# A change to a kernel

A Trainium2 kernel in raw Bass. Each change is traced through the code before it is run; then its result is given, and at the end why.

## The inputs

From the reference program:

~~~python
D_MODEL = 2048
BATCH = 1
SEQ = 256
DEPTH = 1
DEC_BATCH = 8
DEC_SEQ = 4
PAST_LEN = 2048
PAGE_SIZE = 128
MIX_A = D_MODEL // 2
MIX_B = D_MODEL - MIX_A
A_HEAD = 64
A_HEADS = MIX_A // A_HEAD
A_DECAY_RANK = 64
A_ICL_RANK = 64
A_GATE_RANK = 128
A_GN_EPS = A_HEAD * 1e-5
B_HEADS = 4
B_DV = MIX_B // B_HEADS
B_DQK = B_DV // 2
B_CONV = 4
B_CHUNK = 64
PEER_HEADS = 8
PEER_NKEYS = 128
PEER_NEXP = PEER_NKEYS * PEER_NKEYS
PEER_DKEY = 256
PEER_TOPK = 16
PEER_BLOCK = 128
NORM_EPS = 1e-6
A_SHIFT_COLS = 3 * MIX_A + A_DECAY_RANK + A_ICL_RANK + A_GATE_RANK
B_QK_COLS = 2 * B_HEADS * B_DQK
B_REST_COLS = 2 * MIX_B + 2 * B_HEADS
N_IN = A_SHIFT_COLS + B_QK_COLS + B_REST_COLS
A_SPLITS = (MIX_A, 2 * MIX_A, 3 * MIX_A, 3 * MIX_A + A_DECAY_RANK, 3 * MIX_A + A_DECAY_RANK + A_ICL_RANK)
B_SPLITS = (MIX_B, 2 * MIX_B, 2 * MIX_B + B_HEADS)
kernel_name = 'hybrid_rwkv7_mlstm_peer_step'
~~~

The reference program's inputs, by name, type and shape:

~~~text
x_prompt: float32 [1, 256, 2048]
x_sample: float32 [8, 4, 2048]
c_prompt: float32 [1, 2048]
c_sample: float32 [8, 2048]
state_rwkv_shift: float32 [1, 8, 3328]
state_rwkv_wkv: float32 [1, 8, 16, 64, 64]
state_mlstm_conv: float32 [1, 8, 3, 1024]
state_mlstm_C: float32 [1, 8, 4, 128, 256]
state_mlstm_n: float32 [1, 8, 4, 128]
state_mlstm_m: float32 [1, 8, 4]
w_ada: float32 [1, 2048, 12288]
b_ada: float32 [1, 12288]
norm_mix_g: float32 [1, 2048]
w_in: float32 [1, 2048, 6408]
a_mu: float32 [1, 3328]
a_w0: float32 [1, 1024]
a_w2: float32 [1, 64, 1024]
a_a0: float32 [1, 1024]
a_a2: float32 [1, 64, 1024]
a_g2: float32 [1, 128, 1024]
a_kk: float32 [1, 1024]
a_ka: float32 [1, 1024]
a_rk: float32 [1, 16, 64]
a_lnw: float32 [1, 1024]
a_lnb: float32 [1, 1024]
b_conv_w: float32 [1, 4, 1024]
b_conv_b: float32 [1, 1024]
b_ig_bias: float32 [1, 4]
b_fg_bias: float32 [1, 4]
b_norm_g: float32 [1, 1024]
w_out: float32 [1, 2048, 2048]
norm_ffn_g: float32 [1, 2048]
peer_wq: float32 [1, 2048, 2048]
peer_keys: float32 [1, 2, 8, 128, 128]
peer_u: float32 [1, 16384, 2048]
peer_v: float32 [1, 16384, 2048]
w_ada_final: float32 [2048, 4096]
b_ada_final: float32 [4096]
norm_final_g: float32 [2048]
~~~

## The kernel

This version passes the check below. Parts that the changes do not touch are left out, as marked.

~~~python
import math
from contextlib import ExitStack
import numpy as np
import concourse.bass as bass
from concourse import mybir
F32 = mybir.dt.float32
F32R = mybir.dt.float32r
U32 = mybir.dt.uint32
ALU = mybir.AluOpType
ACT = mybir.ActivationFunctionType
AX = mybir.AxisListType
P = 128
D = 2048
KT = D // P
TP, NB, TS = 256, 8, 4
SM = NB * TS
N = TP + SM
NS = NB + 1
# ... lines 19 to 21 left out
SHIFT = 3 * MIX + 256
AT = SHIFT // P
BH, DQK, DV = 4, 128, 256
# ... lines 25 to 29 left out
PH, NK, TOPK = 8, 128, 16
# ... lines 31 to 42 left out
PRM, PRM_N = columns([
# ... lines 44 to 49 left out
M_MODS = M_CST0 + CST0_N
# ... lines 51 to 62 left out
QUARTER = NK // 4
# ... lines 64 to 66 left out
M_ACTS = M_H2HI + KT * N
M_VACT = M_ACTS + 2 * QUARTER * N
M_PICKT = M_VACT + 8 * N
M_X1 = 45200
M_HOT = M_X1 + KT * N
GATE_TOKENS = 12
HOT_TOKENS = GATE_TOKENS // 3
# ... lines 74 to 76 left out
M_TMP = M_HOT + 3 * HOT_TOKENS * 2 * NK
# ... lines 78 to 132 left out
    def link(self, ins):
        self.n = self.n + 1
        ins.then_inc(self.sem, 1)
        self.eng.wait_ge(self.sem, self.n)
def build(nc, T):
    ctx = ExitStack()
    with ctx:
        kept = ctx.enter_context(nc.sbuf_tensor("kept", [P, M_BASE], F32))
        staged = ctx.enter_context(nc.sbuf_tensor("staged", [P, ARENA - M_BASE], F32))
        ps = [ctx.enter_context(nc.psum_tensor(f"bank{i}", [P, 512], F32)) for i in range(8)]
        sems = {}
        def S(name):
            if name not in sems:
                sems[name] = ctx.enter_context(nc.semaphore(name))
            return sems[name]
        def words(at, *dims, rows=P, first=0):
            mem, at = (kept, at) if at < M_BASE else (staged, at - M_BASE)
            v = mem[first:first + rows, at:at + math.prod(dims)]
            if len(dims) > 1:
                names = "abcd"[:len(dims)]
                v = v.rearrange(f"p ({' '.join(names)}) -> p {' '.join(names)}", **dict(zip(names[1:], dims[1:])))
            return v
# ... lines 155 to 158 left out
        def prm(name, i=None, n=1, rows=P, first=0):
            at, size = PRM[name]
            return words(M_PRM + at + (i or 0), n if i is not None else size, rows=rows, first=first)
        def aux(name, *dims, rows=P):
            return words(M_AUX + AUX[name][0], *(dims or (AUX[name][1],)), rows=rows)
        def over(v, axis, n):
            v = v.unsqueeze(axis)
            return v.broadcast_to([n if i == axis else d for i, d in enumerate(v.shape)])
        ident, ones, iota = cst0("ident"), cst0("ones"), cst0("iota")
        blk = cst1("blk")
        mods = words(M_MODS, 8, KT, NS)
        SH_A, SC_A, G_A, SH_C, SC_C, G_C, SH_F, SC_F = range(8)
# ... lines 171 to 300 left out
        best = words(M_VACT + 9 * PH * TOPK, 3, PH, TOPK)
# ... lines 302 to 308 left out
        xo = x1
        ysq = words(M_ACTS, KT, N)
        yn = words(M_ACTS + KT * N, KT, N)
        rms3 = words(M_ACTS + 2 * KT * N, 2, N)
        gain3 = words(M_ACTS + 2 * KT * N + 2 * N, KT, NS)
# ... lines 314 to 322 left out
        ring_lo = parts("ring_lo", M_RING, RING_SLOTS, D)
        hi_front = [parts("hi_front0", q5, D), parts("hi_front1", M_ADAS, D)]
        hi_peer = parts("hi_peer", M_HI2, 2, D)
        h_hi, h_lo = parts("h_hi", q5 + D, KT, N), parts("h_lo", M_H, KT, N)
        assert q5 + D + KT * N <= za
# ... lines 328 to 331 left out
        def samp(v):
            names = " ".join("xyz"[:len(v.shape) - 2])
            return v[..., TP:N].rearrange(f"p {names} (b t) -> p {names} b t", t=TS)
# ... lines 335 to 341 left out
        SEG = QUARTER
        segments = [("u", 0), ("u", 1), ("v", 0), ("u", 2), ("v", 1), ("u", 3), ("v", 2), ("v", 3)]
        n_end = n_p + len(segments) * SEG
# ... lines 345 to 350 left out
        def acts_split_n(n):
            s = (n - n_p) // SEG
            return SEG * sum(what == "v" for what, _ in segments[:s]) + (n - n_p) % SEG
        def hi_slot(n):
            return hi_front[n % 2] if n < n_ada1 else hi_peer[:, n % 2]
# ... lines 356 to 362 stand in the diff
        HI_ORDER = [0, 1, 2, 4] + [kt for b in range(3, KT - 3, 2) for kt in (b, b + 3)] + [13, 15]
        def xn_made(kt):
            return XN_ORDER.index(kt) + 1
        def h2_high(kt):
            at = HI_ORDER.index(kt)
# ... lines 368 to 371 left out
        def head_rows(f, n=8):
            return slice(64 + 32 * (f // 4), 64 + 32 * (f // 4) + n)
        PART = [slice(64 * e, 64 * e + 64) for e in range(2)]
        QUAD = [slice(32 * e, 32 * e + 32) for e in range(4)]
# ... lines 376 to 387 left out
        ada_order = [SC_A, SH_A, G_A, SH_C, SC_C, G_C, SH_F, SC_F]
# ... lines 389 to 399 left out
        def _(sp):
            def load(n, src, i=0, wait=True):
                if wait:
                    sp.wait_ge(used, i * RING_SLOTS + (n - RING_SLOTS + 1))
                sp.dma_start(ring[n % RING_SLOTS], src).then_inc(landed[n % RING_SLOTS], 16)
            def ada(j):
                part = ada_order[j]
                w, at = (T["w_ada"], part * D) if part < 6 else (T["w_adaf"], (part - 6) * D)
                for b in range(4):
                    for q in range(4):
                        n = ada_tile(j, b) + q
                        src = w[q * 512:(q + 1) * 512, at + b * 512:at + (b + 1) * 512]
                        if n >= RING_SLOTS:
                            sp.wait_ge(used, n - RING_SLOTS + 1)
                        sp.dma_start(ring[n % RING_SLOTS].rearrange("p (k c) -> p k c", k=4),
                                     src.rearrange("(k p) c -> p k c", p=P)).then_inc(landed[n % RING_SLOTS], 16)
            def tiles(n, src, count, at=0):
                with sp.Fori(0, count // RING_SLOTS) as i:
                    for j in range(RING_SLOTS):
                        load(n + j, src[bass.ds(i * RING_SLOTS + (at + j), 1)].rearrange("o p c -> (o p) c"), i)
            def load_gates(q, i, slot):
                sp.wait_ge(S("gates_applied"), i * 2 + (8 * (q - 1) + slot + 1))
                at = bass.ds(i * (2 * CHUNK * QUARTER) + slot * CHUNK * QUARTER, CHUNK * QUARTER)
                sp.dma_start(gates_in[slot], gates_dram[q - 1][:, at]).then_inc(S(f"gates_in{slot}"), 16)
            for j in range(2):
                ada(j)
            tiles(n_z, T["w_in"], 24, AT)
            tiles(n_z + 24, T["w_in"], 24)
            for j in range(2):
                load(n_z + 48 + j, T["w_in"][24 + j])
            for j in range(2, 8):
                ada(j)
            tiles(n_wo, T["w_out"], KT)
            tiles(n_q, T["w_q"], KT)
            v_dram = T["peer_v"].rearrange("(a b) d -> b a d", b=NK)
            for s, (what, q) in enumerate(segments):
                n0 = n_p + s * SEG
                if s == 3:
                    for slot in range(2):
                        sp.wait_ge(S(f"gates_stored{slot}"), 16 * (2 * GATE_BODIES + 1))
                if what == "u" and q < 2:
                    tiles(n0, T["peer_u"], SEG, q * QUARTER)
                elif what == "u":
                    with sp.Fori(0, SEG // 8) as i:
                        for j in range(8):
                            load(n0 + j, T["peer_u"][bass.ds(i * 8 + (q * QUARTER + j), 1)].rearrange("o p c -> (o p) c"),
# ... lines 446 to 448 left out
                else:
                    for half in range(2):
                        with sp.Fori(0, SEG // 16) as i:
                            for j in range(8):
                                n = n0 + half * SEG // 2 + j
                                src = v_dram[bass.ds(i * 16 + (q * QUARTER + 2 * j), 2), :,
                                             half * D // 2:(half + 1) * D // 2]
                                sp.wait_ge(used, i * 8 + (n - RING_SLOTS + 1))
                                sp.dma_start(ring[n % RING_SLOTS].rearrange("p (b d) -> p b d", b=2),
# ... lines 458 to 468 stand in the diff
                                ("hot_done", 3), ("gelu_done", 4), ("gates_copied", 3), ("gates_stored0", 16),
                                ("gates_stored1", 16), ("g_mul", 3), ("x1_squared", 1), ("gates_applied", 2)):
                pool.sem_inc(S(name), count)
            def store_c(h):
                pool.wait_ge(S("upd_used"), (h + 1) * NS)
                pool.dma_start(T["c_s"][h], cring[:, h % 2]).then_inc(S(f"c_stored{h % 2}"), 16)
                pool.dma_start(T["c_p"][h], c_out[:, h % 2]).then_inc(S(f"cp_stored{h % 2}"), 16)
            def lo(n, i=0):
                for c in range(2):
                    cols = slice(c * D // 2, (c + 1) * D // 2)
# ... lines 479 to 481 left out
            def lo_tiles(n, count):
                with pool.Fori(0, count // RING_SLOTS) as i:
# ... lines 484 to 489 left out
            for h in range(BH):
                if h >= 2:
                    pool.wait_ge(S(f"c_stored{h % 2}"), 16)
                pool.dma_start(cring[:, h % 2], T["c0"][h]).then_inc(S(f"c_landed{h % 2}"), 16)
                if h >= 1:
                    store_c(h - 1)
                if h == 1:
                    pool.dma_start(T["m_all"], mo).then_inc(S("small_stored"), 16)
                    pool.dma_start(T["conv_all"], cvo).then_inc(S("small_stored"), 16)
                    pool.dma_start(T["shift_all"], sho).then_inc(S("small_stored"), 16)
            store_c(BH - 1)
            pool.wait_ge(S("c_new"), BH)
            pool.dma_start(T["n_all"], n_out).then_inc(S("n_stored"), 16)
# ... lines 503 to 506 left out
            for p in range(PAIRS):
# ... lines 508 to 512 left out
                for i in range(LEVELS):
# ... lines 514 to 519 left out
                    if p == 0 and (i == 3 or i == 4):
                        half = slice(4 * (i - 3), 4 * (i - 3) + 4)
                        pool.wait_ge(S("ops_ready"), 4)
                        pool.tensor_tensor(k[:, half], r[:, half], k[:, half], ALU.mult).then_inc(S("rk_made"), 1)
                if p == 0:
                    pool.wait_ge(S("rk_made"), 2)
                    pool.tensor_tensor(k, k, over(prm("rk"), 2, N), ALU.mult).then_inc(S("rk_ready"), 1)
            pool.wait_ge(S("y_sum"), CH - 2)
            pool.dma_start(wkv_s, T["wkv0"]).then_inc(S("wkv_landed"), 16)
# ... lines 529 to 535 left out
            pool.dma_start(T["wkv_p"], state).then_inc(S("wkv_stored"), 16)
            pool.wait_ge(S("wkv_new"), MT)
            pool.dma_start(T["wkv_s"], wkv_s).then_inc(S("wkv_stored"), 16)
            pool.wait_ge(S("wkv_stored"), 32)
            pool.wait_ge(S("gated"), MT)
            pool.dma_start(x1, T["x"]).then_inc(S("reloaded"), 16)
            pool.dma_start(keys, T["keys"]).then_inc(S("reloaded"), 16)
# ... lines 543 to 548 left out
            for kt in H2_POOL:
                h2_kt = h2[:, kt, 0:TP]
                pool.wait_ge(S("xn_ready"), xn_made(kt))
                pool.tensor_scalar(h2_kt, h2_kt, mods[:, SH_C, kt, 0:1], None, ALU.add).then_inc(S("pool_shift"), 1)
                if kt > H2_POOL[0]:
                    pool_low(kt - 2)
            pool_low(H2_POOL[-1])
            for j in range(1, RING_SLOTS):
                lo(n_q + j)
# ... lines 558 to 563 stand in the diff
                return pe.matmul(out, lhsT, rhs, start=start, stop=stop)
            def turn(out, in_):
                return pe.transpose(out, in_, ident[0:in_.shape[0], 0:in_.shape[0]])
            def norm_sum(sq, first, bank, parts, step=0):
                for kt in range(parts):
                    if kt == 0 or step:
                        pe.wait_ge(S("squares"), first + kt * step)
                    mm = matmul(ps[bank][:, 0:N], ones, sq[:, kt, :], kt == 0, kt == parts - 1)
                mm.then_inc(S("square_sum"), 1)
# ... lines 573 to 663 left out
            pe.wait_ge(S("exp_done"), 2)
# ... lines 665 to 1025 left out
            pe.wait_ge(S("squares"), 1 + KT)
            matmul(ps[2][:, 0:N], ones, x1sq[:, 0, :], True, False)
            pe.wait_ge(S("x1_squared"), KT + 1)
            matmul(ps[2][:, 0:N], ones, x1sq[:, 1 + (KT - 1) % 2, :], False, True).then_inc(S("square_sum"), 1)
# ... lines 1030 to 1053 left out
            def u_segment(s, q):
                n0 = n_p + s * SEG
                def u_tile(i, j):
                    pe.wait_ge(S("gelu_done"), i * 4 + (q * SEG + j + 1))
                    if q >= 2:
                        pe.wait_ge(S("out_taken"), 16 * (q - 1) - 8 + j + 1)
                    dense(n0 + j, h2_hi, h2_lo, i, j)
                if q == 1:
# ... lines 1062 to 1068 left out
                    with pe.Fori(0, GATE_BODIES) as i:
                        for j in range(4):
                            pe.wait_ge(S("gelu_done"), i * 4 + (q * SEG + 4 + j + 1))
# ... lines 1072 to 1079 left out
            def v_tile(n, i, first, last, taken, gelus=None):
# ... lines 1081 to 1087 left out
                for dt, e in turns:
# ... lines 1089 to 1092 left out
                    if first and e == 0 and taken is not None:
                        pe.wait_ge(S("out_taken"), taken + (dt + 1))
                    cols = slice((e * 8 + dt) * P, (e * 8 + dt + 1) * P)
# ... lines 1096 to 1101 left out
            def v_segment(s, q):
                n0 = n_p + s * SEG
                for half in range(2):
                    n = n0 + half * SEG // 2
                    before = 16 * q + 8 * half - 8
                    for j in range(4):
                        v_tile(n + j, 0, j == 0, False, before if before >= 0 else None,
                               min(q + 2, 4) * SEG if j == half == 0 and s < 7 else None)
                    with pe.Fori(1, 3) as i:
# ... lines 1111 to 1113 left out
                        v_tile(n + j, 3, False, j == 3, None)
            for s, (what, q) in enumerate(segments):
                if what == "u":
                    u_segment(s, q)
                else:
# ... lines 1119 to 1125 stand in the diff
            eps = prm("eps", 0)
            def activate(out, in_, func, **kw):
                return act.activation(out, in_, func, **kw)
            def copy(out, in_):
                return act.activation(out, in_, ACT.Copy)
            def root(out, in_, scale, bias):
                return act.activation(out, in_, ACT.Sqrt, bias=bias, scale=scale)
# ... lines 1133 to 1150 stand in the diff
            def ada_store(j):
                act.wait_ge(S("ada_turned"), parts_turned(j))
                copy(mods[:, ada_order[j]].rearrange("p k s -> p (k s)"),
                     turn_bank(j)[:, 0:KT * NS]).then_inc(S("mods_raw"), 1)
            pending = [(j, q) for j in range(2, 8) for q in range(4)]
# ... lines 1156 to 1164 left out
            def hi(n, i=0):
# ... lines 1166 to 1168 left out
                for c in range(2):
                    cols = slice(c * D // 2, (c + 1) * D // 2)
                    copy(hi_slot(n)[:, cols], ring[n % RING_SLOTS][:, cols]).then_inc(S("hi_ready"), 1)
            def split_hi(src, dst, half, name):
                copy(dst[:, half * 8:(half + 1) * 8], src[:, half * 8:(half + 1) * 8]).then_inc(S("act_hi"), 1)
            act.dma_start(craw, T["c"]).then_inc(S("cond_in"), 16)
            act.dma_start(words(M_PRM, PRM_N), T["prm"]).then_inc(S("const_in"), 16)
            act.dma_start(words(M_CST0, CST0_N), T["cst0"]).then_inc(S("const_in"), 16)
            act.dma_start(words(M_CST1, CST1_N), T["cst1"]).then_inc(S("const_in"), 16)
            for half in range(2):
                act.dma_start(xT[:, half * 8:(half + 1) * 8], T["x"][:, half * 8:(half + 1) * 8]).then_inc(S("const_in"), 16)
            for name, src, dst in (("n0", T["n0"], aux("n0")), ("m0", T["m0"], aux("m0", rows=BH)),
                                   ("conv", T["conv0"], aux("conv")), ("shift", T["shift0"], aux("shift")),
                                   ("wg", T["w_g"], aux("wg")), ("w2", T["w2"], aux("w2")), ("a2", T["a2"], aux("a2")),
                                   ("g2", T["g2"], aux("g2"))):
                act.dma_start(dst, src).then_inc(S("aux_in"), 16)
            act.wait_ge(S("cond_in"), 16)
            activate(csig, craw, ACT.Sigmoid).then_inc(S("cond_sig"), 1)
            act.wait_ge(S("const_in"), 80)
            for kt in range(KT):
                ins = activate(xsq[:, kt, :], xT[:, kt, :], ACT.Square)
            ins.then_inc(S("squares"), 1)
# ... lines 1191 to 1195 left out
            for b in range(4):
# ... lines 1197 to 1201 left out
                kts = slice(4 * b, 4 * b + 4)
# ... lines 1203 to 1205 left out
                act.wait_ge(S("h_ready"), 2 * b + 1)
# ... lines 1207 to 1209 left out
                act.wait_ge(S("h_ready"), 2 * b + 2)
                copy(h_hi[:, kts, TP:N], hT[:, kts, TP:N]).then_inc(S("act_hi"), 1)
# ... lines 1212 to 1215 left out
            with act.Fori(0, 2) as i:
                for j in range(4):
# ... lines 1218 to 1221 left out
                    copy(zqs[:, j % 2, :, 3:7], ps[j % 2][:, TP:N].rearrange("p (b t) -> p b t", t=TS)).then_inc(S("z_free"), 1)
# ... lines 1223 to 1225 left out
                    activate(conv[:, 1, 0:TP + 56], conv[:, 0, 0:TP + 56], ACT.Sigmoid).then_inc(S("sig_ready"), 1)
# ... lines 1227 to 1237 left out
            act.wait_ge(S("exp_arg"), 1)
            chain.link(activate(row["t"], row["t"], ACT.Exp, scale=-1.0))
            activate(row["t"], row["t"], ACT.Ln, bias=ones[0:BH, 0:1]).then_inc(S("exp_done"), 1)
            act.wait_ge(S("exp_arg"), 2)
            activate(row["em"], row["m"], ACT.Exp, scale=-1.0)
            activate(row["ws"], row["ws"], ACT.Exp)
            activate(row["wi"][:, 0:SM], row["wi"][:, 0:SM], ACT.Exp).then_inc(S("exp_done"), 1)
            zxs = zx[:, :, TP + 1:ZXW].rearrange("p s (b t) -> p s b t", t=5)
            shift0 = aux("shift", AT, NB)
            def take_z(i, j, n):
# ... lines 1248 to 1252 left out
                copy(zxs[:, j % 2, :, 1:5], ps[j % 2][:, TP:N].rearrange("p (b t) -> p b t", t=TS)).then_inc(S("z_free"), 1)
# ... lines 1254 to 1262 left out
            activate(low[:, 1, :], low[:, 1, :], ACT.Sigmoid).then_inc(S("low_ready"), 1)
# ... lines 1264 to 1270 left out
            def decays(h):
                act.wait_ge(S("d_ready"), h + 1)
                activate(dd[:, 0, 0:TP + P], dd[:, 0, 0:TP + P], ACT.Exp, scale=-1.0)
                activate(dd[0:SM, 0, TP + P:DW], dd[0:SM, 0, TP + P:DW], ACT.Exp, scale=-1.0).then_inc(S("d_exp"), 1)
            decays(0)
            for h in range(BH):
                act.wait_ge(S("num_used"), h + 1)
                activate(hsq, hh, ACT.Square).then_inc(S("hsq_ready"), 1)
# ... lines 1279 to 1284 left out
                root(rec[:, 1, :], ps[5][:, 0:N], 1.0 / DV, eps).then_inc(S("ms_root"), 1)
# ... lines 1286 to 1290 left out
            for f in range(MT):
                for q, dst, bias in ((0, sig, "w0"), (1, B, "a0")):
                    act.wait_ge(S("low_sum"), 2 * f + q + 1)
                    activate(dst[:, f, :], ps[2 * q + f % 2][:, 0:N], ACT.Sigmoid, bias=prm(bias, f)).then_inc(S("low_used"), 1)
            act.wait_ge(S("kk_sum"), 1)
            root(headed, ps[4][64:128, 0:N], 1.0, prm("zero", 0, rows=64, first=64)).then_inc(S("kk_root"), 1)
# ... lines 1297 to 1304 left out
            activate(ar[:, :, 0, :], sig, ACT.Exp, scale=rate).then_inc(S("decays_ready"), 1)
            activate(ar[:, :, 1, :], lg, ACT.Exp, scale=rate).then_inc(S("decays_ready"), 1)
            act.wait_ge(S("k_new"), 1)
            activate(kd, lg, ACT.Exp, scale=-rate).then_inc(S("decays_ready"), 1)
# ... lines 1309 to 1378 left out
            for f in range(MT):
# ... lines 1380 to 1382 left out
                activate(tn[:, f % 2, :], ymix[:, f, :], ACT.Square).then_inc(S("ysq_ready"), 1)
                act.wait_ge(S("var_sum"), f + 1)
                root(hrt[:, f % 2, :], ps[f % 2][:, 0:N], 1.0 / AHD, prm("gneps", 0)).then_inc(S("var_root"), 1)
# ... lines 1386 to 1391 left out
            for half in range(2):
                split_hi(ymix, y_hi, half, "y")
            with act.Fori(0, KT // 4) as i:
                for j in range(4):
                    act.wait_ge(used, i * 4 + (n_wo + j + 1))
                    act.wait_ge(S("out_free"), i * 4 + (j + 3))
                    activate(x1sq[:, 1 + j % 2, :], x1[:, bass.ds(i * 4 + j, 1)].rearrange("p o n -> p (o n)"), ACT.Square
                             ).then_inc(S("x1_squared"), 1)
                    hi(n_wo + j + 2, i)
            norm_root(rms2, 2, 2)
            for at, kt in enumerate(HI_ORDER):
                if at == 2:
                    act.wait_ge(S("h_ready"), 9)
# ... lines 1405 to 1408 left out
                else:
                    act.wait_ge(S("xn_ready"), xn_made(kt))
                    activate(h2_hi[:, kt, 0:TP], h2[:, kt, 0:TP], ACT.Identity, bias=mods[:, SH_C, kt, 0:1]
                             ).then_inc(S("act_hi"), 1)
            with act.Fori(0, KT // 4) as i:
# ... lines 1414 to 1417 left out
            for b in range(3):
                w = P if b < 2 else SM
                act.wait_ge(S("scores"), b + 1)
                for q in range(4):
                    ins = copy(sc[0:w, b, 4 * q:4 * q + 4].rearrange("p g k -> p (g k)"), ps[4 * (b % 2) + q][0:w, :])
# ... lines 1423 to 1429 stand in the diff
                        hi(n0 + j + 2, i)
# ... lines 1431 to 1436 stand in the diff
                        act.wait_ge(S("g_mul"), i * 12 + (3 * j + e + 4))
                        copy(stage[j % 2][:, :, e * HOT_TOKENS:(e + 1) * HOT_TOKENS, :],
                             ps[4 + e][:, 0:HOT_TOKENS * NK].rearrange("p (t q k) -> p q t k", q=4, k=QUARTER)[:, 1:4]
                             ).then_inc(S("gates_copied"), 1)
# ... lines 1441 to 1445 left out
                if s == 1:
                    for j in range(4):
                        tile(0, j)
                    with act.Fori(0, GATE_BODIES) as i:
                        for j in range(4):
                            tile(i, 4 + j)
# ... lines 1452 to 1473 stand in the diff
            link = chain.link
            tt = dve.tensor_tensor
            stt = dve.scalar_tensor_tensor
            def ts(out, in_, s1, s2, op0, op1=None):
                if op1 is None:
                    return dve.tensor_scalar(out, in_, s1, None, op0)
                return dve.tensor_scalar(out, in_, s1, s2, op0, op1)
# ... lines 1481 to 1499 stand in the diff
                    dve.wait_ge(S("act_hi"), HI_BASE[name] + half + 1)
                    if name == "h":
                        dve.wait_ge(S("gates_ready"), half + 1)
                    tt(dst[:, kts], src[:, kts], hi[:, kts].bitcast(F32), ALU.subtract).then_inc(S("act_split"), 1)
# ... lines 1504 to 1506 left out
            dve.wait_ge(S("norm_root"), 1)
            link(dve.reciprocal(rms[:, 1, :], rms[:, 0, :]))
# ... lines 1509 to 1512 left out
            link(stt(out=gain, in0=mods[:, SC_A], scalar=1.0, in1=over(prm("gmix"), 2, NS), op0=ALU.add, op1=ALU.mult))
            for kt in range(KT):
                stt(out=hT[:, kt, 0:TP], in0=xT[:, kt, 0:TP], scalar=gain[:, kt, 0:1], in1=rms[:, 1, 0:TP],
                    op0=ALU.mult, op1=ALU.mult)
            hs = samp(hT)
            link(tt(hT[:, :, TP:N], xT[:, :, TP:N], over(rms[:, 1, TP:N], 1, KT), ALU.mult))
            link(tt(hs, hs, over(gain[:, :, 1:], 3, TS), ALU.mult))
            for b in range(4):
                kts = slice(4 * b, 4 * b + 4)
                m = mods[:, SH_A, kts]
                dve.wait_ge(S("mods_raw"), 2 + b)
                tt(m, m, over(prm("bada", SH_A * KT + 4 * b, 4), 2, NS), ALU.add).then_inc(S("h_ready"), 1)
                dve.wait_ge(S("h_ready"), 2 * b + 1)
                tt(hs[:, kts], hs[:, kts], over(mods[:, SH_A, kts, 1:], 3, TS), ALU.add).then_inc(S("h_ready"), 1)
                for kt in range(4 * b, 4 * b + 4):
                    dve.wait_ge(S("act_hi"), HI_BASE["h"] + 5 * b + kt % 4 + 1)
                    stt(out=h_lo[:, kt, 0:TP], in0=hT[:, kt, 0:TP], scalar=mods[:, SH_A, kt, 0:1],
                        in1=h_hi[:, kt, 0:TP].bitcast(F32), op0=ALU.add, op1=ALU.subtract).then_inc(S("act_split"), 1)
                dve.wait_ge(S("act_hi"), HI_BASE["h"] + 5 * b + 5)
                tt(h_lo[:, kts, TP:N], hT[:, kts, TP:N], h_hi[:, kts, TP:N].bitcast(F32), ALU.subtract
# ... lines 1533 to 1537 left out
            for is_k in range(2):
                scale = 1.0 if is_k == 0 else DQK ** -0.5
# ... lines 1540 to 1561 left out
            stt(out=row["t"], in0=row["f"], scalar=-1.0, in1=row["f"], op0=ALU.mult, op1=ALU.max).then_inc(S("exp_arg"), 1)
            dve.wait_ge(S("exp_done"), 1)
# ... lines 1564 to 1575 left out
            dve.tensor_copy(mo, row["m"][:, TP - 1:N:TS]).then_inc(S("exp_arg"), 1)
# ... lines 1577 to 1692 left out
            dve.reciprocal(headed, headed).then_inc(S("kk_inverse"), 1)
# ... lines 1694 to 1721 left out
            for p in range(PAIRS):
# ... lines 1723 to 1730 left out
                def add_bank(dst, q, bank):
                    tt(heads(dst, q), heads(dst, q), ps[bank][:, :].rearrange("p (h t) -> p h t", h=8),
                       ALU.add).then_inc(S("t_added"), 1)
                dve.wait_ge(S("eye_set"), p + 1)
                dve.wait_ge(S("masked_ready"), LEVELS * p + 1)
                for q in range(2):
                    tt(heads(Tt, q), heads(Tt, q), heads(mk[0], q), ALU.add).then_inc(S("t_added"), 1)
# ... lines 1738 to 1754 left out
                for fh in range(2):
                    fs = slice(4 * fh, 4 * fh + 4)
                    for j in range(2):
# ... lines 1758 to 1764 left out
                        tt(Mt[:, fs, j, :], src[:, :, L:2 * L], over(eye, 1, 4), ALU.add).then_inc(S("mr_done"), 1)
# ... lines 1766 to 1777 left out
            for e, dst in enumerate((Btok_s, vtok_s2)):
                dve.tensor_copy(dst.rearrange("p h x -> p (h x)"), ps[e][:, 256:512]).then_inc(S("tok_done"), 1)
# ... lines 1780 to 1798 left out
            for fi in range(2):
                dve.wait_ge(S("wkv_sum"), fi + 1)
                for g in range(4):
                    s_f = wkv_s[:, 2 * g + fi]
                    tt(s_f, s_f, ps[(0, 1, 4, 5)[g]][:, :].rearrange("p (b i) -> p b i", b=NB), ALU.add).then_inc(S("wkv_added"), 1)
                    dve.wait_ge(S("wkv_added"), 4 * fi + g + 1)
                    tt(s_f, s_f, over(cen_s[:, 2 * g + fi, :], 2, AHD), ALU.mult).then_inc(S("wkv_new"), 1)
            for f in range(MT):
                dve.wait_ge(S("mean_sum"), f + 1)
                stt(out=ymix[:, f, :], in0=ps[f % 4][:, 0:N], scalar=-1.0 / AHD, in1=ymix[:, f, :], op0=ALU.mult,
                    op1=ALU.add).then_inc(S("centred"), 1)
# ... lines 1810 to 1833 left out
            with dve.Fori(0, KT // 4) as i:
                chain.n = i * 4 + base
                for j in range(4):
                    dve.wait_ge(S("x1_squared"), i * 4 + (j + 1))
                    dve.wait_ge(S("squares"), i * 4 + (j + 1))
                    tt(sums, sums, x1sq[:, 1 + (j + 1) % 2], ALU.add).then_inc(S("squares"), 1)
# ... lines 1840 to 1849 left out
            dve.wait_ge(S("norm_root"), 2)
            link(dve.reciprocal(ps[3][:, 0:N], rms2[:, 0, :]))
            def h2_low(kt):
                dve.wait_ge(S("act_hi"), h2_high(kt))
                stt(out=h2_lo[:, kt, 0:TP], in0=h2[:, kt, 0:TP], scalar=mods[:, SH_C, kt, 0:1],
                    in1=h2_hi[:, kt, 0:TP].bitcast(F32), op0=ALU.add, op1=ALU.subtract).then_inc(S("act_split"), 1)
            def h2_row(kt):
                stt(out=h2[:, kt, 0:TP], in0=x1[:, kt, 0:TP], scalar=gain2[:, kt, 0:1], in1=ps[3][:, 0:TP],
                    op0=ALU.mult, op1=ALU.mult).then_inc(S("xn_ready"), 1)
            lows = list(H2_DVE)
            for at, kt in enumerate(XN_ORDER):
                h2_row(kt)
                if at == 1:
                    link(tt(h2[:, :, TP:N], h2[:, :, TP:N], over(ps[3][:, TP:N], 1, KT), ALU.mult))
                    tt(h2s, h2s, over(mods[:, SH_C, :, 1:], 3, TS), ALU.add).then_inc(S("h_ready"), 1)
# ... lines 1865 to 1913 left out
            dve.memset(best[2 * SM:P, 2], 0.0).then_inc(S("exp_arg"), 1)
            dve.wait_ge(S("exp_done"), 3)
# ... lines 1916 to 1928 left out
            def hot_rows(i, j, e):
                token = i * (4 * GATE_TOKENS) + (j * GATE_TOKENS + e * HOT_TOKENS)
                dve.wait_ge(S("hot_done"), i * 12 + (3 * j + e + 1))
                for t in range(HOT_TOKENS):
                    def at(row):
                        return pickT[:, row, bass.ds(token + t, 1)]
                    ts(hot1[:, e, t, :], ps[7][:, 0:NK], at(0), at(2), ALU.is_equal, ALU.mult)
# ... lines 1936 to 1952 left out
            def split_acts(n, q, at, i=0):
                dve.wait_ge(used, i * 4 + (n - 1))
                a = acts[q % 2][:, bass.ds(i * 8 + at, 2), :]
                dve.tensor_copy(act_hi[:, n % 2], a).then_inc(S("acts_hi"), 1)
                dve.wait_ge(S("acts_hi"), i * 4 + (acts_split_n(n) + 1))
                tt(act_lo[:, n % 2], a, act_hi[:, n % 2].bitcast(F32), ALU.subtract).then_inc(S("acts_split"), 1)
            def v_acts(s, q):
                n0 = n_p + s * SEG
                if s != 7:
                    split_acts(n0, q, 0)
                for half in range(2):
                    n1 = n0 + half * SEG // 2
                    if s == 6:
                        for j in range(1, 16):
                            split_acts(n1 + j, q, 2 * j)
                            if half == 0 and j == 1:
# ... lines 1969 to 1974 stand in the diff
                                split_acts(n1 + j, q, 2 * j, i)
                        for j in range(13, 16):
                            split_acts(n1 + j, q, 2 * j)
                    if half == 0:
                        split_acts(n1 + SEG // 2, q, 0)
                    elif s == 6:
                        dve.wait_ge(S("gates_applied"), 8 * 3 + 2)
                        split_acts(n0 + SEG, 3, 0)
                    for dt in range(8):
                        k_ = 16 * q + 8 * half + dt
                        if k_:
                            dve.wait_ge(S("out_taken"), k_)
                        if dt < 7:
                            dve.wait_ge(S("v_sum"), 7 * (2 * q + half) + dt + 1)
                        else:
                            dve.wait_ge(used, n1 + SEG // 2)
                        m = half * 8 + dt
                        gated_add(ps[dt], xo[:, m, :], mods[:, G_C, m, 0:1], mods[:, G_C, m, 1:NS]
                                  ).then_inc(S("out_taken"), 1)
            for s, (what, q) in enumerate(segments):
                if s == 1:
# ... lines 1996 to 1998 left out
                    dve.wait_ge(S("gelu_done"), SEG + 4)
                    with dve.Fori(0, GATE_BODIES - 1) as i:
# ... lines 2001 to 2007 left out
                elif what == "u" and q:
                    dve.wait_ge(S("gelu_done"), q * SEG + 4)
                    with dve.Fori(0, 4) as i:
                        for slot in range(2):
                            apply_gates(q - 1, i, slot)
                elif what == "v":
                    if q:
# ... lines 2015 to 2021 stand in the diff
}
def tiled(w):
    c = w.shape[1] // P
    return np.ascontiguousarray(w.reshape(KT, P, c, P).transpose(2, 1, 0, 3)).reshape(c, P, D)
# ... lines 2026 to 2028 left out
def kernel(x_prompt, x_sample, c_prompt, c_sample, state_rwkv_shift, state_rwkv_wkv, state_mlstm_conv,
# ... lines 2030 to 2038 left out
    prm = np.zeros((P, PRM_N), f)
    def vec(name, a):
        at, n = PRM[name]
        prm[:, at:at + n] = A(a).reshape(n, P).T
    for name, a in (("mu", a_mu), ("w0", a_w0), ("a0", a_a0), ("kk", a_kk), ("ka", a_ka), ("rk", a_rk), ("lnw", a_lnw),
                    ("lnb", a_lnb), ("convw", b_conv_w), ("convb", b_conv_b), ("bnorm", b_norm_g),
                    ("gmix", norm_mix_g), ("gffn", norm_ffn_g), ("gfin", norm_final_g)):
# ... lines 2046 to 2048 left out
    prm[0:BH, at] = A(b_ig_bias)[0]
    prm[32:32 + BH, at] = A(b_fg_bias)[0]
    prm[:, PRM["eps"][0]] = 1e-6
    prm[:, PRM["gneps"][0]] = AHD * 1e-5
# ... lines 2053 to 2060 left out
    x = np.concatenate([A(x_prompt)[0], A(x_sample).reshape(SM, D)])
    c = np.concatenate([A(c_prompt), A(c_sample)])
    u = A(peer_u)[0].reshape(NK, NK, KT, P)
    ins = {
        "x": by_tile(x), "c": by_tile(c), "prm": prm, "cst0": c0, "cst1": c1,
        "w_ada": A(w_ada)[0], "w_adaf": A(w_ada_final), "w_in": tiled(w_in0[:, 0:6400]), "w_g": w_g.reshape(P, -1),
        "w_out": tiled(A(w_out)[0]), "w_q": tiled(A(peer_wq)[0]),
        "peer_u": np.ascontiguousarray(u.transpose(1, 3, 2, 0)).reshape(NK, P, D), "peer_v": A(peer_v)[0],
        "keys": A(peer_keys)[0].transpose(3, 0, 1, 2).reshape(P, 2 * PH, NK),
# ... lines 2070 to 2078 left out
    arrays, T = {}, {}
    for name, a in ins.items():
        arrays[f"in_{name}"] = np.ascontiguousarray(a)
        T[name] = nc.dram_tensor(f"in_{name}", a.shape, F32, kind="ExternalInput").ap()
    for name, shape in OUTS.items():
        T[name] = nc.dram_tensor(f"out_{name}", shape, F32, kind="ExternalOutput").ap()
# ... lines 2085 to 2088 left out
    shift = o["shift_all"].transpose(2, 1, 0).reshape(NS, SHIFT)
# ... lines 2090 to 2098 left out
~~~

## The check

Each version is built for the chip and then run in the instruction-level simulator with its race detector on. The run must end, and the outputs must be finite and agree with the reference within bounds. A version can fail by a data race, a semaphore race, a deadlock, NaN or inf, wrong values, a read of memory that it has not written, or a refusal by the build. The simulator fills memory that was never written with NaN and refuses most reads of bytes that still belong to an earlier tile.

## Change 1, to the kernel above

~~~diff
--- before.py
+++ after.py
@@ -356,7 +356,7 @@
         SPLITS = {"h": (4, 5), "y": (8, 1), "h2": (8, 1)}
         HI_BASE = {"h": 1, "y": 21, "h2": 23}
         SPLIT_BASE = {"h": 1, "y": 21, "h2": 23}
-        NORM_BASE = {3: KT}
+        YN_POOL = [kt for kt in range(KT) if kt % 2 == 1]
         H2_POOL = list(range(3, KT, 2))
         H2_DVE = [kt for kt in range(KT) if kt not in H2_POOL]
         XN_ORDER = [0, 1, 3, 2] + [kt for b in range(5, KT, 2) for kt in (b, b - 1)]
@@ -458,11 +458,12 @@
                                              src.rearrange("b a d -> a b d")).then_inc(landed[n % RING_SLOTS], 16)
                                 if s == 6 and j % 4 == 3:
                                     load_gates(3, half * 2 + i, j // 4)
-            for half in range(2):
-                sp.wait_ge(S("y_done"), half + 1)
-                sp.wait_ge(S("y_done_act"), half + 1)
-                sp.dma_start(T["y"][:, half * 8:(half + 1) * 8], yn[:, half * 8:(half + 1) * 8]).then_inc(S("y_stored"), 16)
-            sp.wait_ge(S("y_stored"), 32)
+            sp.wait_ge(S("y_done"), 1)
+            for b in range(4):
+                sp.wait_ge(S("y_done_act"), 2 * b + 2)
+                sp.wait_ge(S("y_done_pool"), 2 * b + 2)
+                sp.dma_start(T["y"][:, 4 * b:4 * b + 4], yn[:, 4 * b:4 * b + 4]).then_inc(S("y_stored"), 16)
+            sp.wait_ge(S("y_stored"), 64)
         @block.gpsimd
         def _(pool):
             for name, count in (("z_free", 2), ("zq_free", 2), ("zx_free", 2), ("out_free", 2), ("q_free", 2),
@@ -558,6 +559,10 @@
             lo_tiles(n_q + RING_SLOTS, n_end - n_q - RING_SLOTS)
             for slot in range(2):
                 pool.wait_ge(S(f"c_stored{slot}"), 32)
+            for kt in YN_POOL:
+                pool.wait_ge(S("xn_ready"), KT + kt + 1)
+                pool.tensor_scalar(yn[:, kt, 0:TP], yn[:, kt, 0:TP], mods[:, SH_F, kt, 0:1], None, ALU.add
+                                   ).then_inc(S("y_done_pool"), 1)
         @block.tensor
         def _(pe):
             def matmul(out, lhsT, rhs, start=True, stop=True):
@@ -1119,7 +1124,12 @@
                     pe.wait_ge(S("gates_copied"), 12 * GATE_BODIES + 3)
                     v_segment(s, q)
             pe.wait_ge(S("out_taken"), 57)
-            norm_sum(ysq, 2 + KT, 0, KT, 1)
+            pe.wait_ge(S("y_half_sum"), 1)
+            matmul(ps[0][:, 0:N], ones, ysq[:, 0, :], True, False)
+            for kt in range(8, KT):
+                pe.wait_ge(S("squares"), 1 + KT + kt + 1)
+                mm = matmul(ps[0][:, 0:N], ones, ysq[:, kt, :], False, kt == KT - 1)
+            mm.then_inc(S("square_sum"), 1)
         @block.scalar
         def _(act):
             chain = Chain(act, S("act_step"))
@@ -1133,18 +1143,6 @@
             def norm_root(roots, c, bank):
                 act.wait_ge(S("square_sum"), c)
                 root(roots[:, 0, :], ps[bank][:, 0:N], 1.0 / D, eps).then_inc(S("norm_root"), 1)
-            def affine(dst, gains, shift, c, half, done):
-                act.wait_ge(S("xn_ready"), NORM_BASE[c] + half + 1)
-                for kt in range(half * 8 + 1, half * 8 + 8, 2):
-                    ins = activate(dst[:, kt, 0:TP], dst[:, kt, 0:TP], ACT.Identity, bias=mods[:, shift, kt, 0:1],
-                                   scale=gains[:, kt, 0:1])
-                ins.then_inc(done, 1)
-            def affine_split(dst, dst_hi, gains, shift, c, name):
-                for half in range(2):
-                    affine(dst, gains, shift, c, half, S("h_ready_act"))
-                    act.wait_ge(S("h_ready"), READY_BASE[c] + half + 1)
-                    act.wait_ge(S("h_ready_act"), NORM_BASE[c] + half + 1)
-                    split_hi(dst, dst_hi, half, name)
             def ada_take(j, quarter):
                 act.wait_ge(used, ada_tile(j, quarter) + 4)
                 copy(adas[:, quarter * P:(quarter + 1) * P], ada_bank(j, quarter)[:, 0:P]).then_inc(S("ada_copied"), 1)
@@ -1423,7 +1421,6 @@
                 ins.then_inc(S("score_copied"), 1)
             for s, (what, q) in enumerate(segments):
                 n0 = n_p + s * SEG
-                bodies = SEG // 4 - (s == 0 or s == len(segments) - 1)
                 def tile(i, j, ahead=True):
                     act.wait_ge(used, i * 4 + (n0 + j + 1))
                     if ahead:
@@ -1431,6 +1428,9 @@
                     if what == "u":
                         activate(acts[q % 2][:, bass.ds(i * 4 + j, 1), :].rearrange("p o n -> p (o n)"), ps[j % 4][:, 0:N],
                                  ACT.Gelu).then_inc(S("gelu_done"), 1)
+                def y_square(kt):
+                    act.wait_ge(S("out_taken"), 48 + kt + 1)
+                    activate(ysq[:, kt, :], xo[:, kt, :], ACT.Square).then_inc(S("squares"), 1)
                 def take_gates(i, j):
                     act.wait_ge(S(f"gates_stored{j % 2}"), i * 32 + 16 * (j // 2 + 1))
                     for e in range(3):
@@ -1452,22 +1452,39 @@
                             take_gates(i, j)
                     for j in range(4):
                         tile(1 + GATE_BODIES, j)
-                else:
-                    with act.Fori(0, bodies) as i:
+                elif s == 0:
+                    with act.Fori(0, SEG // 4 - 1) as i:
                         for j in range(4):
                             tile(i, j)
-                    if s == 0:
-                        act.wait_ge(S("exp_arg"), 3)
-                        activate(best, best, ACT.Exp).then_inc(S("exp_done"), 1)
-                    if bodies < SEG // 4:
+                    act.wait_ge(S("exp_arg"), 3)
+                    activate(best, best, ACT.Exp).then_inc(S("exp_done"), 1)
+                    for j in range(4):
+                        tile(SEG // 4 - 1, j)
+                elif s == 7:
+                    with act.Fori(0, 4) as i:
                         for j in range(4):
-                            tile(bodies, j, s == 0 or j < 2)
-            for kt in range(KT):
-                act.wait_ge(S("out_taken"), 48 + kt + 1)
-                activate(ysq[:, kt, :], xo[:, kt, :], ACT.Square).then_inc(S("squares"), 1)
+                            tile(i, j)
+                    for j in range(4):
+                        tile(4, j)
+                        for kt in (2 * j, 2 * j + 1):
+                            y_square(kt)
+                    with act.Fori(0, 2) as i:
+                        for j in range(4):
+                            tile(i, 20 + j)
+                    for j in range(4):
+                        tile(SEG // 4 - 1, j, j < 2)
+                else:
+                    with act.Fori(0, SEG // 4) as i:
+                        for j in range(4):
+                            tile(i, j)
+            root(words(M_TMP, 1), eps, 1.0 / D, eps)
+            for kt in range(8, KT):
+                y_square(kt)
             norm_root(rms3, 3, 0)
-            for half in range(2):
-                affine(yn, gain3, SH_F, 3, half, S("y_done_act"))
+            for kt in range(0, KT, 2):
+                act.wait_ge(S("xn_ready"), KT + kt + 1)
+                activate(yn[:, kt, 0:TP], yn[:, kt, 0:TP], ACT.Identity, bias=mods[:, SH_F, kt, 0:1]
+                         ).then_inc(S("y_done_act"), 1)
         @block.vector
         def _(dve):
             chain = Chain(dve, S("dve_step"))
@@ -1481,19 +1498,6 @@
             def add_bias(first, count):
                 m = mods[:, first:first + count].rearrange("p m k s -> p (m k) s")
                 link(tt(m, m, over(prm("bada", first * KT, count * KT), 2, NS), ALU.add))
-            def norm(src, dst, roots, gains, shift, scale, g, c, done):
-                link(stt(out=gains, in0=mods[:, scale], scalar=1.0, in1=over(prm(g), 2, NS), op0=ALU.add, op1=ALU.mult))
-                dve.wait_ge(S("norm_root"), c)
-                link(dve.reciprocal(roots[:, 1, :], roots[:, 0, :]))
-                for half in range(2):
-                    kts = slice(half * 8, (half + 1) * 8)
-                    tt(dst[:, kts], src[:, kts], over(roots[:, 1, :], 1, 8), ALU.mult).then_inc(S("xn_ready"), 1)
-                    dve.wait_ge(S("xn_ready"), NORM_BASE[c] + half + 1)
-                    for kt in range(half * 8, (half + 1) * 8, 2):
-                        ts(dst[:, kt, 0:TP], dst[:, kt, 0:TP], gains[:, kt, 0:1], mods[:, shift, kt, 0:1], ALU.mult, ALU.add)
-                    s_ = samp(dst[:, kts])
-                    link(tt(s_, s_, over(gains[:, kts, 1:], 3, TS), ALU.mult))
-                    tt(s_, s_, over(mods[:, shift, kts, 1:], 3, TS), ALU.add).then_inc(done, 1)
             def split_lo(src, hi, dst, name):
                 for half in range(2):
                     kts = slice(half * 8, (half + 1) * 8)
@@ -1969,6 +1973,16 @@
                                 dve.wait_ge(S("gelu_done"), 4 * SEG + 4)
                             if j % 4 == 3:
                                 apply_gates(3, 2 * half + j // 8, j // 4 % 2)
+                    elif s == 7 and half == 1:
+                        for j in range(1, 16):
+                            split_acts(n1 + j, q, 2 * j)
+                            if j == 9:
+                                dve.wait_ge(S("squares"), 1 + KT + 8)
+                            if j >= 9:
+                                link(tt(ysq[:, 0], ysq[:, 0], ysq[:, j - 8], ALU.add))
+                        link(stt(out=gain3, in0=mods[:, SC_F], scalar=1.0, in1=over(prm("gfin"), 2, NS), op0=ALU.add,
+                                 op1=ALU.mult))
+                        dve.sem_inc(S("y_half_sum"), 1)
                     else:
                         with dve.Fori(0, 3) as i:
                             for j in range(1, 5):
@@ -2015,7 +2029,16 @@
                         dve.wait_ge(S("gates_applied"), 8 * q + 2)
                     v_acts(s, q)
             dve.wait_ge(S("out_taken"), 64)
-            norm(xo, yn, rms3, gain3, SH_F, SC_F, "gfin", 3, S("y_done"))
+            yns = samp(yn)
+            link(tt(yns, samp(xo), over(gain3[:, :, 1:], 3, TS), ALU.mult))
+            dve.wait_ge(S("norm_root"), 3)
+            link(dve.reciprocal(ps[3][:, 0:N], rms3[:, 0, :]))
+            for kt in range(KT):
+                stt(out=yn[:, kt, 0:TP], in0=xo[:, kt, 0:TP], scalar=gain3[:, kt, 0:1], in1=ps[3][:, 0:TP],
+                    op0=ALU.mult, op1=ALU.mult).then_inc(S("xn_ready"), 1)
+                if kt == 3:
+                    link(tt(yn[:, :, TP:N], yn[:, :, TP:N], over(ps[3][:, TP:N], 1, KT), ALU.mult))
+                    tt(yns, yns, over(mods[:, SH_F, :, 1:], 3, TS), ALU.add).then_inc(S("y_done"), 1)
 OUTS = {
     "y": (P, KT, N), "shift_all": (P, AT, NS), "wkv_p": (P, MT, AHD), "wkv_s": (P, MT, NB, AHD),
     "conv_all": (P, MT, NS, 3), "c_p": (BH, P, DV), "c_s": (BH, P, NB, DV), "n_all": (P, BH, NS), "m_all": (BH, NS),
~~~

### Trace

1. Hunks in order.
 - Constants: `NORM_BASE` goes, `YN_POOL` = 1, 3, …, 15 comes in.
 - SP: the y store becomes four DMAs of 4 tiles, waiting on `y_done`, `y_done_act`, `y_done_pool`; `y_stored` ends at 64.
 - Pool: eight in-place shifts on odd tiles of `yn`.
 - PE: the last norm sum uses `ysq[:, 0]` and tiles 8 to 15, into bank 0, behind `y_half_sum`.
 - ACT: `affine` and `affine_split` go; segment 7 is unrolled in parts with `y_square`; one extra `root` goes into `words(M_TMP, 1)`; even tiles of `yn` get the shift.
 - DVE: `norm` goes; segment 7 half 1 is unrolled, adds squares and makes `gain3`; the tail is rewritten around `ps[3]`.

2. Removed helpers. `affine`, `affine_split` and `norm` index `NORM_BASE`, whose only key is 3. Any call with another `c` would have failed at build before, so the two removed calls (`affine(yn…3…)` and `norm(xo, yn…3…)`) look like the only ones. `norm`'s waits were `norm_root` and `xn_ready`; the new tail keeps `dve.wait_ge(S("norm_root"), 3)`.

3. ACT tile coverage. SEG = 32.
 - Segment 0: Fori 7 gives tiles 0–27, then `tile(7, j)` gives 28–31, all with `ahead`, matching `s == 0 or j < 2`.
 - Segment 7: Fori 4 gives 0–15, `tile(4, j)` 16–19, `tile(i, 20 + j)` for i = 0, 1 gives 20–27, `tile(7, j, j < 2)` 28–31.
 - `hi(n0 + j + 2, i)` with j = 20 gives n0+22. The base shift of 20 is a multiple of 4 and of 2, so ring and `hi_slot` parities agree with the rolled form.
 Every tile occurs once.

4. Layout, with N = 288 and QUARTER = 32. `ysq` is M_ACTS rows 0–15 and `yn` rows 16–31, both in the span of `acts[0]`. `rms3` is rows 32–33 and `gain3` begins at row 34 (144 words), so these lie in `acts[1]`, rows 0–2, taking the buffers as consecutive. Segment 7 (q = 3) reads `acts[1]`. Does the early `gain3` destroy live gates? It is issued after `split_acts(n1 + 15, …)`. Row 2 was last read by `split_acts(n1 + 1, q, 2)`. That split feeds PE through `acts_split`, and later splits wait `used` n−1, up to n0+30, so the read has finished. PE consumes `act_hi`/`act_lo`, not `acts`. No live value is lost.

5. Early `ysq` writes into `acts[0]`. `y_square(0)` waits `out_taken` 49, the first add of segment 7, after segment 6's last split of q = 2. The split results were consumed before those sums could finish. `y_square(7)` waits 56, the last add of half 0. `xo[:, kt]` is final at 48+kt+1, because the q = 3 pass is the last addition to each row.

6. Deadlock around the new ACT wait? `tile(4, 0)` needs `used` n0+17. PE's tile n0+16 needs banks freed at `before` = 48, hence `out_taken` 49–56, which DVE's half 0 supplies after making split n0+16. Those adds do not need ACT to be past tile 4: dt = 7 waits only `used` n0+16. `y_square(7)` follows `tile(4, 3)`, whose `used` n0+20 needs splits through n0+19, which DVE makes at j = 1, 2, 3. DVE first stops for squares at j = 9, after `used` n0+24. PE could reach n0+24 only after ACT did `hi` for it at tile 22, behind all eight early squares. No cycle forms.

7. Counts on `squares`. The earlier total is 1+KT = 17, consistent with the old `2 + KT` base. DVE waits 25, eight tiles. PE waits 1+16+8+1 = 26 for tile 8 and 33 for tile 15. ACT alone increments in this stretch, in order, so each threshold is unambiguous.

8. The partial sum. j = 9 … 15 adds `ysq[1]` … `ysq[7]` into `ysq[0]`: seven adds, eight tiles. Each `link` waits its own completion. Could `dve.sem_inc(S("y_half_sum"), 1)` fire early, being sequencer work? The Trainium skill's PSUM page warns that sequencer increments do not signal completion of earlier engine work, but here the wait inside the linked `gain3` comes first, and the add links were waited before that. PE then reads a finished row 0.

9. Chain count: the new links are unrolled Python calls outside a Fori, and `split_acts` uses `acts_hi` rather than the chain. The old tail also linked after these segments, so the host-side count was already valid there.

10. Banks. PE writes bank 0 after `out_taken` 57, the half 1 dt = 0 add (48+8+1), and the remaining DVE adds use banks 1–7. ACT reads bank 0 after `square_sum` 3. DVE writes `ps[3]` after `out_taken` 64 and `norm_root` 3; nothing else then touches that bank. The reciprocal writes fp32, and each `stt` has one PSUM input, which the Trainium skill's PSUM page permits.

11. Tail values. Sample columns: x·gain3, then ·1/rms, then +SH_F. The first product is linked; the second comes at kt = 3, linked; the third raises `y_done`. Prompt columns: `stt` gives x·gain3/rms, `xn_ready` becomes KT+kt+1, then ACT (even) or Pool (odd) adds `SH_F`. The removed affine applied gain and shift together, so the result agrees. `gain3` = (SC_F + 1)·gfin is written before use.

12. Last consumers. Block b holds tiles 4b to 4b+3, two even and two odd, so 2b+2 on each semaphore is exact: 2, 4, 6, 8. `y_done` at 1 covers every sample column. ACT and Pool touch columns 0:TP only, disjoint from DVE's TP:N writes. The operands are all SBUF for Pool, with a [P, 1] scalar, as in its H2 shifts. Four stores give 64.

13. The extra `root(words(M_TMP, 1), eps, 1.0 / D, eps)`. It reads parameters and writes one word at 45200 + 4608 + 3072 = 52880. It is finite and never consumed by a printed line. ACT reaches it after `used` n0+32, while DVE may still be in its last `gated_add`. Does that helper keep a sample temporary at M_TMP? Its body and the definitions using M_TMP are left out. If it does, nothing printed orders the two writes. This stays open.

14. Weighing: no printed line gives a fault. Deadlock, counts, layout and arithmetic close. The riskiest access whose order is visible is the early `gain3` over `acts[1]`, closed by `dve.wait_ge(used, i * 4 + (n - 1))` in the later splits. The one exposure is a possible data race on the M_TMP word, resting on unseen lines. The forecast is a pass, with that reservation.

Verdict before the run: it passes the check (chance of passing: 62 in 100).

### Result

The version passed the check. It also gave the right result on a Trainium2 chip.

## Why change 1 passed

A near version deadlocked:

~~~text
DeadlockException: Deadlock detected!
simulate(): machine quiescent with 41 timeline(s) still parked — deadlock:
  core 0 I-14278: parked on SemWait { wait: SyncWait { sync_type: semaphore, id: 230, ant_name: Some("acts_split"), wait_mode: sem_ge_imm, wait_value: Some(114), wait_reg: None }, receive_overhead_ns: 29 }
  core 0 I-1
~~~

From that version to this one:

~~~diff
--- before.py
+++ after.py
@@ -1975,9 +1975,10 @@
                                 apply_gates(3, 2 * half + j // 8, j // 4 % 2)
                     elif s == 7 and half == 1:
-                        dve.wait_ge(S("squares"), 1 + KT + 8)
                         for j in range(1, 16):
                             split_acts(n1 + j, q, 2 * j)
-                            if 5 <= j < 12:
-                                ins = link(tt(ysq[:, 0], ysq[:, 0], ysq[:, j - 4], ALU.add))
+                            if j == 9:
+                                dve.wait_ge(S("squares"), 1 + KT + 8)
+                            if j >= 9:
+                                link(tt(ysq[:, 0], ysq[:, 0], ysq[:, j - 8], ALU.add))
                         link(stt(out=gain3, in0=mods[:, SC_F], scalar=1.0, in1=over(prm("gfin"), 2, NS), op0=ALU.add,
                                  op1=ALU.mult))
~~~

The easiest place to break was the cycle among ACT, PE and DVE in segment 7. ACT makes two early squares after each of `tile(4, 0)` to `tile(4, 3)`, so the eighth waits for `used` n0+20, which means PE has finished tile n0+19 and so has its split. DVE makes the splits n0+17 to n0+31 in the unrolled loop of half 1.

The placement under `if j == 9:`, after `split_acts(n1 + j, q, 2 * j)`, keeps it right. DVE has then issued the splits through n0+25 before it waits for `squares` at 1 + 16 + 8 = 25.

The near version put that wait before the loop. DVE had split only n0+16, which brings `acts_split` to 96 + 16 + 1 = 113. PE could finish n0+16. ACT passed `tile(4, 0)`, made two squares (17 + 2 = 19), then waited in `tile(4, 1)` for `used` n0+18. Tile n0+17 needs 96 + 17 + 1 = 114, the value in the message. The parked instruction is likely PE's, since the body of `v_tile` is left out. DVE waited for 25 and never made that split.

The rule comes from the code and the message: a wait must not precede the work on which its increments depend.

The trace in hindsight. Step 6 decided it: it placed the splits at j = 1, 2, 3 before the stop at j = 9, and so named the cycle that the near version closes. 

Step 6's remark about `hi` needs waits that tie PE to it, which lie in left-out lines. The argument stands without it, because the last printed waits before the eighth square are `used` n0+20 and `out_taken` 56; the waits inside ACT's `hi` are left out.

Step 13 rested on the left-out body of `gated_add`. The run settles that the race detector reported nothing there; whether that helper uses the `M_TMP` word is still not printed. The right result on the chip fits this but does not prove an order.

To carry over. When a consumer's wait is put into a loop that also feeds the producer, count which trips the producer needs before its last increment. Check that those trips are issued before the wait.
